# A change to a kernel

A Trainium2 kernel in Tile for eight cores. Each change is traced through the code before it is run; then its result is given, and at the end why.

## The inputs

From the reference program:

~~~python
D_MODEL = 1024
BATCH = 1
SEQ = 1024
DEPTH = 1
SSM_EXPAND = 2
SSM_D_INNER = SSM_EXPAND * D_MODEL
SSM_HEAD_DIM = 64
SSM_HEADS = SSM_D_INNER // SSM_HEAD_DIM
SSM_GROUPS = 8
SSM_STATE = 128
SSM_CONV = 4
SSM_CHUNK = 256
SSM_XBC = SSM_D_INNER + 2 * SSM_GROUPS * SSM_STATE
SC_WIDTH = D_MODEL
SC_CONV = 3
D_IN_PROJ = SSM_D_INNER + SSM_XBC + SSM_HEADS + 4 * SC_WIDTH
SPLIT_Z = SSM_D_INNER
SPLIT_XBC = SPLIT_Z + SSM_XBC
SPLIT_DT = SPLIT_XBC + SSM_HEADS
SPLIT_SCB = SPLIT_DT + SC_WIDTH
SPLIT_SCC = SPLIT_SCB + SC_WIDTH
SPLIT_SCX = SPLIT_SCC + SC_WIDTH
N_BRANCH = 2
DN_ALPHA = (2 * DEPTH) ** 0.25
DN_BETA = (8 * DEPTH) ** -0.25
LN_EPS = 1e-5
RMS_EPS = 1e-5
DT_MIN = 1e-3
DT_MAX = 1e-1
kernel_name = "hybrid_ssd_shortconv_gated_merge"
_drawn_inputs = setup_float32
def setup_float32(seed: int = 0) -> dict:
    key = jax.random.key(0)
    ks = jax.random.split(key, 20)
    f32 = jnp.float32
    nrm = lambda k, shape, sc: jax.random.normal(k, shape, f32) * sc
    u_dt = jax.random.uniform(ks[7], (DEPTH, SSM_HEADS), f32)
    dt0 = jnp.exp(u_dt * (math.log(DT_MAX) - math.log(DT_MIN)) + math.log(DT_MIN))
    dt_bias = dt0 + jnp.log(-jnp.expm1(-dt0))
    return {
        "x": nrm(ks[0], (BATCH, SEQ, D_MODEL), 1.0),
        "c": nrm(ks[1], (BATCH, D_MODEL), 1.0),
        "w_mod": nrm(ks[2], (DEPTH, D_MODEL, 3 * D_MODEL), 0.5 * D_MODEL ** -0.5),
        "b_mod": nrm(ks[3], (DEPTH, 3 * D_MODEL), 0.01),
        "w_in": nrm(ks[4], (DEPTH, D_MODEL, D_IN_PROJ), D_MODEL ** -0.5),
        "conv_ssm_w": nrm(ks[5], (DEPTH, SSM_CONV, SSM_XBC), SSM_CONV ** -0.5),
        "conv_ssm_b": nrm(ks[6], (DEPTH, SSM_XBC), 0.01),
        "dt_bias": dt_bias,
        "a_log": jnp.log(jax.random.uniform(ks[8], (DEPTH, SSM_HEADS), f32, 1.0, 16.0)),
        "d_skip": 1.0 + nrm(ks[9], (DEPTH, SSM_HEADS), 0.1),
        "ssm_norm_w": 1.0 + nrm(ks[10], (DEPTH, SSM_D_INNER), 0.1),
        "conv_sc_w": nrm(ks[11], (DEPTH, SC_CONV, SC_WIDTH), SC_CONV ** -0.5),
        "w_branch_a": nrm(ks[12], (DEPTH, SSM_D_INNER, D_MODEL), DN_BETA * SSM_D_INNER ** -0.5),
        "w_branch_b": nrm(ks[13], (DEPTH, SC_WIDTH, D_MODEL), DN_BETA * SC_WIDTH ** -0.5),
        "w_gate": nrm(ks[14], (DEPTH, D_MODEL, N_BRANCH * D_MODEL), D_MODEL ** -0.5),
        "b_gate": nrm(ks[15], (DEPTH, N_BRANCH * D_MODEL), 0.01),
        "w_out": nrm(ks[16], (DEPTH, D_MODEL, D_MODEL), DN_BETA * D_MODEL ** -0.5),
        "ln_g": 1.0 + nrm(ks[17], (DEPTH, D_MODEL), 0.1),
        "ln_b": nrm(ks[18], (DEPTH, D_MODEL), 0.01),
    }
def setup_float32(seed=0):
    import zlib
    import numpy as np
    out = dict(_drawn_inputs(seed))
    spreads = {}
    factors = {'b_mod': 8.0,
     'conv_ssm_b': 8.0,
     'd_skip': 8.0,
     'ssm_norm_w': 6.386,
     'b_gate': 30.065,
     'ln_b': 5.848}
    for name, (base, spread) in spreads.items():
        noise = np.random.default_rng([zlib.crc32(name.encode()), seed]).standard_normal(out[name].shape)
        drawn = base * np.exp(spread * noise) if base else spread * noise
        out[name] = __import__('jax').numpy.asarray(drawn.astype(out[name].dtype))
    for name, factor in factors.items():
        out[name] = (out[name] * factor).astype(out[name].dtype)
    return out
def setup_inputs():
    return {k: jnp.asarray(v).astype(jnp.bfloat16) for k, v in setup_float32(0).items()}
~~~

## The kernel

This version passes the check below. Lines that stand in the diff are not repeated here, as marked.

~~~python
from concourse import mybir
import concourse.bass as bass
from concourse.libnrt import logical_to_physical_core_id, PhysicalAddress, get_fabric
A = mybir.AluOpType
AF = mybir.ActivationFunctionType
# ... lines 6 to 18 stand in the diff
        "ssm_norm_w": (None, ALLC),
        "conv_sc_w": (None, None, ALLC),
    }
def core_address(logical, node):
    return PhysicalAddress.from_phys(
        logical_to_physical_core_id(logical, node, trn_type="TRN2"), node_id=node)
def route_mask(a, b):
    return get_fabric().get_dma_mask(a.rid, int(a.se_id), b.rid, int(b.se_id))
def kernel(tc, ins, outs):
# ... lines 28 to 71 stand in the diff
            SY.dma_start(out=rows[8:12, :], in_=cw[:, bass.ds(pid * 128 + 2048, 128)])
            SY.dma_start(out=rows[12:16, :], in_=cw[:, bass.ds(pid * 128 + 3072, 128)])
# ... lines 74 to 129 stand in the diff
                hvv = work("rs_h", [128, 8], F32)
                t = work("rs_t", [128, 8], F32)
                V.tensor_scalar(sh[:, 0:n], v.bitcast(I32), 1, None, op0=A.logical_shift_right)
                V.tensor_scalar(y[:, 0:n], sh[:, 0:n], -1, 0x5F3759DF, op0=A.mult, op1=A.add)
                V.tensor_scalar(hvv[:, 0:n], v, -0.5, None, op0=A.mult)
                yf = y[:, 0:n].bitcast(F32)
                for _ in range(iters):
                    V.tensor_tensor(t[:, 0:n], yf, yf, op=A.mult)
# ... lines 138 to 202 stand in the diff
            act = [keep(f"act{t}", [128, 1024]) for t in range(4)]
            cx = keep("cx", [128, 1026])
            for t in range(4):
                P.memset(raw[t][:, 0:3], 0.0)
            P.memset(cx[:, 0:2], 0.0)
# ... lines 208 to 247 stand in the diff
                scc = b512()
                S.activation(scc[:], pc[:], AF.Copy)
# ... lines 250 to 259 stand in the diff
                    nxt = b512()
                    V.scalar_tensor_tensor(nxt[:], cx[:, o + k:o + k + 512], scw[:, k:k + 1], acc[:],
                                           op0=A.mult, op1=A.add)
                    acc = nxt
                gv = b512()
                V.tensor_tensor(gv[:], g1[:], acc[:], op=A.mult)
# ... lines 266 to 288 stand in the diff
                na = work("na", [128, 8, 4], F32)
                V.scalar_tensor_tensor(na[:], dtv[:], -1.0, dtv[:], op0=A.mult, op1=A.min)
# ... lines 291 to 328 stand in the diff
                S.activation(xb[:], ptr[:], AF.Copy)
                x4 = xb[:, 0:2, :].rearrange("p a (b c) -> p (a b) c", c=64)
                xdt = work("xdt", [128, 4, 64])
                V.tensor_tensor(xdt[:], x4, hb(dth[:, j, :]), op=A.mult)
                xw = work("xw", [128, 4, 64])
# ... lines 334 to 345 stand in the diff
                y1 = work("y1", [128, 4, 64])
                if j > 0:
                    T.matmul(py[:, 1], act[3][:, cs], states[-1][:], start=True, stop=True)
                    y0 = work("y0", [128, 4, 64])
                    V.tensor_tensor(y0[:], py[:, 1], hb(edt[:, 0, j, :]), op=A.mult)
                    P.tensor_tensor(xd[:], y0[:], xd[:], op=A.add)
                    V.tensor_tensor(y1[:], py[:, 0], xd[:], op=A.add)
                else:
                    V.tensor_tensor(y1[:], py[:, 0], xd[:], op=A.add)
                if j < 7:
                    psn = ps("cs", [128, 4, 64])
                    T.matmul(psn[:], xb[:, 2, :], xw[:], start=True, stop=True)
                    st = work("state", [128, 4, 64], bufs=3)
                    if j > 0:
                        sd = work("sd", [128, 4, 64], F32, bufs=1)
                        P.tensor_tensor(sd[:], states[-1][:], hb(edt[:, 1, j, :]), op=A.mult)
                        V.tensor_tensor(st[:], psn[:], sd[:], op=A.add)
                    else:
# ... lines 364 to 380 stand in the diff
                    for c in range(2):
# ... lines 382 to 468 stand in the diff
                return ot
            def store(cg, h, ot):
                recv = cg.sems[h]
                for arm in tc.SwitchCoreId([POOL]):
                    node = arm.node_id_4
                    r = arm.logical % 8
                    base = arm.logical - r
                    root = core_address(base, node)
                    cg.remote_dma(fin[h][:, r, :], ot[:], remote_sem=recv, pid=root.pnc, routing_id=root.rid,
                                  dma_engine_mask=route_mask(arm.pa, root))
                    if r == 0:
                        total = sum(bin(route_mask(core_address(base + q, node), root)).count("1")
                                    for q in range(8))
                        cg.wait_inc(recv, total, acquire=[fin[h]])
                od = outs[0][0].rearrange("(h r t) (c f) -> h c t r f", h=2, r=8, c=2)
                for c in range(2):
# ... lines 485 to 490 stand in the diff
~~~

## The check

Each version is built for the chip and then run in the instruction-level simulator with its race detector on. The run must end, and the outputs must be finite and agree with the reference within bounds. A version can fail by a data race, a semaphore race, a deadlock, NaN or inf, wrong values, a read of memory that it has not written, or a refusal by the build. The simulator fills memory that was never written with NaN and refuses most reads of bytes that still belong to an earlier tile. Tile gives a tile its slot at its first write; tiles of one tag take their slots in the order in which the code first writes them, while other ready work may be reordered; a deadlock over slots is found when the kernel is built. The race detector takes semaphore waits and drains, with what follows from them, as order. Queue order serves between TensorE's matmuls and transposes, except in the row-tile case below; on another engine it does not order a compute instruction's write after an earlier compute instruction's read, whatever the distance. It also counts as data races, when nothing orders them, two engines on one PSUM bank and 32-partition quadrant, reads included; two matmuls from different row tiles of one tiling mode into one bank and quadrant; and two Pool instructions in which different Q7 cores both read or both write the same 16 partitions, the cores being counted from each operand's start partition. A wait on an engine's compute instruction covers its earlier compute instructions. Most reads of SBUF or PSUM bytes last written under another tensor's name are refused, padding included.

## Change 1, to the kernel above

~~~diff
--- before.py
+++ after.py
@@ -6,13 +6,15 @@
 BF = mybir.dt.bfloat16
 F32 = mybir.dt.float32
 I32 = mybir.dt.int32
+AX = mybir.AxisListType
+SP = mybir.EngineType.SP
 POOL = mybir.EngineType.Pool
 ALPHA = 2.0 ** 0.25
 ALLC = ("core_a", "core_b", "hbm")
 def input_shard_spec():
     return {
-        "w_mod": (None, None, ALLC),
-        "b_mod": (None, ALLC),
+        "c": (None, ALLC),
+        "w_mod": (None, ALLC, None),
         "dt_bias": (None, ALLC),
         "a_log": (None, ALLC),
         "d_skip": (None, ALLC),
@@ -28,44 +30,55 @@
     nc = tc.nc
     groups = [list(range(8))]
     V, S, P, T, SY = nc.vector, nc.scalar, nc.gpsimd, nc.tensor, nc.sync
+    def after(a, b, sync=True):
+        kind = mybir.DependencyClass.Sync if sync else mybir.DependencyClass.NoSync
+        tc.add_manual_dep(a.ins, b.ins.name, mybir.DependencyInfo(kind, mybir.DependencyReason.DATA))
     with tc.sbuf_pool(name="keep", bufs=1) as kp, \
             tc.sbuf_pool(name="work", bufs=2) as wp, \
-            tc.psum_pool(name="ps", bufs=1) as pp:
+            tc.psum_pool(name="ps", bufs=1) as pp, \
+            tc.manual_schedule(engines={SP}):
         def keep(name, shape, dt=BF):
             return kp.tile(shape, dt, name=name)
         def work(name, shape, dt=BF, bufs=2):
             return wp.tile(shape, dt, name=name, tag=name, bufs=bufs)
-        def ps(tag, shape, dt=F32, bufs=1):
-            return pp.tile(shape, dt, name="p_" + tag, tag=tag, bufs=bufs)
-        modall = keep("modall", [128, 8, 3], F32)
+        def ps(tag, shape, dt=F32):
+            return pp.tile(shape, dt, name="p_" + tag, tag=tag, bufs={"mm": 3, "tr": 2, "cs": 2, "y": 1}[tag])
+        modall = keep("modall", [128, 8, 16], F32)
+        gatall = keep("gatall", [128, 8, 8], F32)
+        uT = [keep(f"uT{h}", [128, 8, 512]) for h in range(2)]
         yrecv = [keep(f"yrecv{h}", [128, 8, 192]) for h in range(2)]
         wa = keep("wa", [128, 16, 1024])
         wo = keep("wo", [128, 8, 1024])
         win = keep("win", [128, 10240])
         fin = [win[:, 4096 * h:4096 * h + 4096].rearrange("p (r f) -> p r f", r=8) for h in range(2)]
-        shared = [modall[:]] + [t[:] for t in yrecv]
-        with tc.collective(replica_groups=groups, shared_outs=shared, sems=3) as cc:
-            cb = keep("cb", [11, 128])
-            S.dma_start(out=cb[0:8, :], in_=ins["c"][0].rearrange("(k f) -> k f", f=128))
-            S.dma_start(out=cb[8:11, :], in_=ins["b_mod"][0].rearrange("(k f) -> k f", f=128))
-            xt = [wa[:, i, :] for i in range(8)]
-            def load_x(i):
-                SY.dma_start(out=xt[i], in_=ins["x"][0, 128 * i:128 * i + 128, :])
-            wmod = wo[:, 0:3, :].rearrange("p a b -> p (a b)").rearrange("p (k n) -> p k n", k=8)
-            load_x(0)
-            for q in range(2):
-                SY.dma_start(out=wmod[:, 4 * q:4 * q + 4, :],
-                             in_=ins["w_mod"][0].rearrange("(k p) n -> p k n", p=128)[:, 4 * q:4 * q + 4, :])
-            for i in range(1, 4):
-                load_x(i)
+        shared = [modall[:], gatall[:]] + [t[:] for t in uT + yrecv]
+        with tc.collective(replica_groups=groups, shared_outs=shared, sems=6) as cc:
+            def broadcast(slot, out, src, **kw):
+                inc = cc.remote_dma_broadcast_einops(out, src, remote_sem=cc.sems[slot], **kw)
+                cc.wait_inc(cc.sems[slot], inc, acquire=[out])
+            gather_all = dict(repeat="R p f -> S p R f")
+            wmod = wo[:, 0:3, :].rearrange("p a b -> p (a b)")
+            xo = keep("xo", [128, 1024])
+            ccol = keep("ccol", [128, 1])
+            S.dma_start(out=wmod[:, 0:1024], in_=ins["w_mod"][0, :, 0:1024])
+            S.dma_start(out=ccol[:], in_=ins["c"].rearrange("o p -> p o"))
+            S.dma_start(out=wmod[:, 1024:2048], in_=ins["w_mod"][0, :, 1024:2048])
+            rows2 = keep("rows2", [45, 128])
+            S.dma_start(out=rows2[0:24, :], in_=ins["b_mod"][0].rearrange("(k f) -> k f", f=128))
+            S.dma_start(out=rows2[24:40, :], in_=ins["b_gate"][0].rearrange("(k f) -> k f", f=128))
+            S.dma_start(out=rows2[40:43, :], in_=ins["conv_sc_w"][0])
+            S.dma_start(out=rows2[43:45, :], in_=ins["ssm_norm_w"][0].rearrange("(k f) -> k f", f=128))
             pid = SY.partition_id()
+            for h in range(2):
+                SY.dma_start(out=xo[64 * h:64 * h + 64, :], in_=ins["x"][0, bass.ds(pid * 64 + 512 * h, 64), :])
             win_d = ins["w_in"][0].rearrange("(k p) n -> p k n", p=128)
             def load_win(off, base, n):
                 t = win[:, off:off + 8 * n].rearrange("p (k n) -> p k n", k=8)
-                SY.dma_start(out=t, in_=win_d[:, :, bass.ds(pid * n + base, n)])
-                return t
-            w_xs = load_win(0, 2048, 256)
-            rows = keep("rows", [41, 128])
+                return t, SY.dma_start(out=t, in_=win_d[:, :, bass.ds(pid * n + base, n)])
+            w_xs, _ = load_win(0, 2048, 256)
+            w_dt = keep("w_dt", [128, 8, 4])
+            SY.dma_start(out=w_dt[:], in_=win_d[:, :, bass.ds(pid * 4 + 6144, 4)])
+            rows = keep("rows", [20, 128])
             cw, cbi = ins["conv_ssm_w"][0], ins["conv_ssm_b"][0]
             for t in range(2):
                 SY.dma_start(out=rows[4 * t:4 * t + 4, :], in_=cw[:, bass.ds(pid * 256 + 128 * t, 128)])
@@ -74,56 +87,20 @@
             SY.dma_start(out=rows[16:18, :], in_=cbi[bass.ds(pid * 256, 256)].rearrange("(k f) -> k f", f=128))
             SY.dma_start(out=rows[18:19, :], in_=cbi[bass.ds(pid * 128 + 2048, 128)].unsqueeze(0))
             SY.dma_start(out=rows[19:20, :], in_=cbi[bass.ds(pid * 128 + 3072, 128)].unsqueeze(0))
-            SY.dma_start(out=rows[20:23, :], in_=ins["conv_sc_w"][0])
-            SY.dma_start(out=rows[23:25, :], in_=ins["ssm_norm_w"][0].rearrange("(k f) -> k f", f=128))
-            SY.dma_start(out=rows[25:41, :], in_=ins["b_gate"][0].rearrange("(k f) -> k f", f=128))
-            w_B = load_win(2048, 4096, 128)
-            w_C = load_win(3072, 5120, 128)
-            for i in range(4, 8):
-                load_x(i)
-            w_dt = keep("w_dt", [128, 8, 4])
-            SY.dma_start(out=w_dt[:], in_=win_d[:, :, bass.ds(pid * 4 + 6144, 4)])
             hv = keep("hv", [128, 12])
             for q, nm in enumerate(("dt_bias", "a_log", "d_skip")):
-                SY.dma_start(out=hv[:, 4 * q:4 * q + 4], in_=ins[nm][0:1, :].broadcast_to([128, 4]))
-            w_z = load_win(4096, 0, 256)
-            w_sc = [load_win(6144 + 1024 * q, 6176 + 1024 * q, 128) for q in range(4)]
-            wg = keep("wg", [128, 8, 2048])
-            wgd = ins["w_gate"][0].rearrange("(k p) n -> p k n", p=128)
-            for q in range(8):
-                SY.dma_start(out=wg[:, :, 256 * q:256 * q + 256], in_=wgd[:, :, 256 * q:256 * q + 256])
-            wb = keep("wb", [128, 8, 1024])
-            wbd = ins["w_branch_b"][0].rearrange("(k p) n -> p k n", p=128)
-            for q in range(4):
-                SY.dma_start(out=wb[:, 2 * q:2 * q + 2, :], in_=wbd[:, 2 * q:2 * q + 2, :])
-            xres = [keep(f"xres{h}", [128, 512]) for h in range(2)]
-            lng = keep("lng", [128, 512])
-            lnb = keep("lnb", [128, 512])
-            for c in range(2):
-                cs = slice(512 * c, 512 * c + 512)
-                for h in range(2):
-                    SY.dma_start(out=xres[h][64 * c:64 * c + 64, :],
-                                 in_=ins["x"][0, bass.ds(pid * 64 + 512 * h, 64), cs])
-                SY.dma_start(out=lng[64 * c:64 * c + 64, :], in_=ins["ln_g"][0:1, cs].broadcast_to([64, 512]))
-                SY.dma_start(out=lnb[64 * c:64 * c + 64, :], in_=ins["ln_b"][0:1, cs].broadcast_to([64, 512]))
+                S.dma_start(out=hv[:, 4 * q:4 * q + 4], in_=ins[nm][0:1, :].broadcast_to([128, 4]))
             ident = keep("ident", [128, 128])
             triu = keep("triu", [128, 128])
             slow = keep("slow", [128, 128])
             ones = keep("ones", [128, 128])
-            triq = keep("triq", [128, 128])
+            eps = keep("eps", [128, 1], F32)
             P.memset(ones[:], 1.0)
             def select(dst, src, op, step=1):
                 P.affine_select(out=dst, in_=src, pattern=[[step, 128]], compare_op=op, fill=0.0,
                                 base=0, channel_multiplier=-step)
             select(ident[:], ones[:], A.is_equal)
-            select(triu[:], ones[:], A.is_ge)
-            select(slow[:], ones[:], A.is_gt, -1)
-            P.tensor_scalar(triq[:], triu[:], 0.25, None, op0=A.mult)
-            pair = keep("pair", [128, 128], F32)
-            P.memset(pair[:], 0.0)
-            for base in (0, 64, -64):
-                P.affine_select(out=pair[:], in_=pair[:], pattern=[[1, 128]], compare_op=A.not_equal,
-                                fill=1.0 / 1024, base=base, channel_multiplier=-1)
+            V.memset(eps[:], 1e-5)
             def rsqrt(v, n, iters=2):
                 sh = work("rs_sh", [128, 8], I32)
                 y = work("rs_y", [128, 8], I32)
@@ -138,65 +115,87 @@
                     V.tensor_tensor(t[:, 0:n], t[:, 0:n], hvv[:, 0:n], op=A.mult)
                     V.scalar_tensor_tensor(yf, t[:, 0:n], 1.5, yf, op0=A.add, op1=A.mult)
                 return yf
-            p_cb = ps("tr", [128, 11], BF, bufs=2)
-            T.transpose(p_cb[:], cb[:], ident[0:11, 0:11])
-            ccol = keep("ccol", [128, 8])
-            V.tensor_copy(ccol[:], p_cb[:, 0:8])
-            bmod = keep("bmod", [128, 3], F32)
-            V.tensor_copy(bmod[:], p_cb[:, 8:11])
-            p_mod = ps("cs", [128, 3])
-            for i in range(3):
+            p_mod = ps("cs", [128, 24])
+            modv = keep("modv", [128, 24], F32)
+            for j in range(16):
+                T.matmul(p_mod[:, j:j + 1], wmod[:, 128 * j:128 * j + 128], ccol[:], start=True, stop=True)
+            modv_i = V.tensor_copy(modv[:, 0:16], p_mod[:, 0:16])
+            broadcast(0, modall[:], modv[:, 0:16], **gather_all)
+            st = keep("ln_st", [128, 12], F32)
+            mv = keep("ln_mv", [128, 2], F32)
+            r = keep("ln_r", [128, 1], F32)
+            for q in range(2):
+                V.bn_stats(st[:, 6 * q:6 * q + 6], xo[:, 512 * q:512 * q + 512])
+            V.bn_aggr(mv[:], st[:])
+            S.activation(r[:], mv[:, 1:2], AF.Ln, bias=eps[:])
+            S.activation(r[:], r[:], AF.Exp, scale=-0.5)
+            xn = keep("xn", [128, 1024])
+            for q in range(2):
+                V.tensor_scalar(xn[:, 512 * q:512 * q + 512], xo[:, 512 * q:512 * q + 512], mv[:, 0:1], r[:],
+                                op0=A.subtract, op1=A.mult)
+            pt = ps("tr", [128, 8, 128], BF)
+            for k in range(8):
+                T.transpose(pt[:, k, :], xn[:, 128 * k:128 * k + 128], ident[:])
+            p_r2 = ps("tr", [128, 45], BF)
+            T.transpose(p_r2[:], rows2[:], ident[0:45, 0:45])
+            col2 = keep("col2", [128, 45], F32)
+            V.tensor_copy(col2[:], p_r2[:])
+            V.tensor_scalar(col2[:, 8:16], col2[:, 8:16], 1.0, None, op0=A.add)
+            scw, nrm = col2[:, 40:43], col2[:, 43:45]
+            bgb = keep("bgb", [128, 16])
+            V.tensor_copy(bgb[:], col2[:, 24:40])
+            ss_ = keep("ss_", [128, 16], F32)
+            V.tensor_reduce(ss_[:], modall[:].rearrange("p r f -> p f r"), axis=AX.X, op=A.add)
+            V.tensor_tensor(ss_[:], ss_[:], col2[:, 0:16], op=A.add)
+            usend = keep("usend", [128, 2, 8, 64])
+            last_u = None
+            for h in range(2):
                 for k in range(8):
-                    T.matmul(p_mod[:, i:i + 1], wmod[:, k, 128 * i:128 * i + 128], ccol[:, k:k + 1],
-                             start=k == 0, stop=k == 7)
-            modv = keep("modv", [128, 3], F32)
-            V.tensor_tensor(modv[:], p_mod[:], bmod[:], op=A.add)
-            inc = cc.remote_dma_broadcast_einops(modall[:], modv[:], remote_sem=cc.sems[0], repeat="R p f -> S p R f")
-            cc.wait_inc(cc.sems[0], inc, acquire=[modall[:]])
-            mflat = modall[:].rearrange("p a b -> p (a b)")
-            sc1 = keep("sc1", [128, 8], F32)
-            shf = keep("shf", [128, 8], F32)
-            gat = keep("gat", [128, 8], F32)
-            V.tensor_scalar(sc1[:], mflat[:, 8:16], 1.0, None, op0=A.add)
-            V.tensor_copy(shf[:], mflat[:, 0:8])
-            V.tensor_copy(gat[:], mflat[:, 16:24])
-            uT = [keep(f"uT{h}", [128, 8, 512]) for h in range(2)]
-            def layer_norm(h):
-                mv = work("ln_mv", [128, 4, 2], F32)
-                xh = [wa[:, 8 + 4 * h + i, :] for i in range(4)]
-                for i in range(4):
-                    st = work("ln_st", [128, 12], F32)
-                    x_ = xt[4 * h + i]
-                    V.bn_stats(st[:, 0:6], x_[:, 0:512])
-                    V.bn_stats(st[:, 6:12], x_[:, 512:1024])
-                    V.bn_aggr(mv[:, i, :], st[:])
-                    ve = work("ln_ve", [128, 1], F32)
-                    V.tensor_scalar(ve[:], mv[:, i, 1:2], 1e-5, None, op0=A.add)
-                    r = rsqrt(ve[:], 1)
-                    nm = work("ln_nm", [128, 1], F32)
-                    V.scalar_tensor_tensor(nm[:], mv[:, i, 0:1], -1.0, r, op0=A.mult, op1=A.mult)
-                    S.activation(xh[i], x_, AF.Identity, scale=r, bias=nm[:])
-                for kk in range(4):
-                    pt = ps("tr", [128, 2, 512], BF, bufs=2)
-                    for i in range(4):
-                        for q in range(2):
-                            k = 2 * kk + q
-                            T.transpose(pt[:, q, 128 * i:128 * i + 128], xh[i][:, 128 * k:128 * k + 128], ident[:])
-                    for q in range(2):
-                        k = 2 * kk + q
-                        if q == 0:
-                            V.tensor_scalar(uT[h][:, k, :], pt[:, q, :], sc1[:, k:k + 1], shf[:, k:k + 1],
-                                            op0=A.mult, op1=A.add)
-                        else:
-                            S.activation(uT[h][:, k, :], pt[:, q, :], AF.Identity,
-                                         scale=sc1[:, k:k + 1], bias=shf[:, k:k + 1])
-            layer_norm(0)
-            p_rows = ps("tr", [128, 41], BF, bufs=2)
-            T.transpose(p_rows[:], rows[:], ident[0:41, 0:41])
-            col = keep("col", [128, 41], F32)
+                    src = pt[:, k, 64 * h:64 * h + 64]
+                    if k % 3 != 2:
+                        last_u = V.tensor_scalar(usend[:, h, k, :], src, ss_[:, 8 + k:9 + k], ss_[:, k:k + 1],
+                                                 op0=A.mult, op1=A.add)
+                    else:
+                        S.activation(usend[:, h, k, :], src, AF.Identity, scale=ss_[:, 8 + k:9 + k],
+                                     bias=ss_[:, k:k + 1])
+                broadcast(1 + h, uT[h][:], usend[:, h].rearrange("p k t -> p (k t)"), **gather_all)
+            uv = [u[:].rearrange("p r (k t) -> p r k t", t=64) for u in uT]
+            w_B, ld = load_win(2048, 4096, 128)
+            after(ld, modv_i)
+            w_C, ld = load_win(3072, 5120, 128)
+            after(ld, last_u)
+            w_z, _ = load_win(4096, 0, 256)
+            w_sc = [load_win(6144 + 1024 * q, 6176 + 1024 * q, 128)[0] for q in range(4)]
+            wg = keep("wg", [128, 8, 2048])
+            wgd = ins["w_gate"][0].rearrange("(k p) n -> p k n", p=128)
+            SY.dma_start(out=wmod[:, 2048:3072], in_=ins["w_mod"][0, :, 2048:3072])
+            for q in range(8):
+                SY.dma_start(out=wg[:, :, 256 * q:256 * q + 256], in_=wgd[:, :, 256 * q:256 * q + 256])
+            wb = keep("wb", [128, 8, 1024])
+            wbd = ins["w_branch_b"][0].rearrange("(k p) n -> p k n", p=128)
+            for q in range(4):
+                SY.dma_start(out=wb[:, 2 * q:2 * q + 2, :], in_=wbd[:, 2 * q:2 * q + 2, :])
+            wad = ins["w_branch_a"][0].rearrange("(k p) n -> p k n", p=128)
+            for q in range(8):
+                SY.dma_start(out=wa[:, 2 * q:2 * q + 2, :], in_=wad[:, 2 * q:2 * q + 2, :])
+            for j in range(16, 24):
+                T.matmul(p_mod[:, j:j + 1], wmod[:, 128 * j:128 * j + 128], ccol[:], start=True, stop=True)
+            V.tensor_copy(modv[:, 16:24], p_mod[:, 16:24])
+            wod = ins["w_out"][0].rearrange("(k p) n -> p k n", p=128)
+            for q in range(4):
+                SY.dma_start(out=wo[:, 2 * q:2 * q + 2, :], in_=wod[:, 2 * q:2 * q + 2, :])
+            lng = keep("lng", [128, 512])
+            lnb = keep("lnb", [128, 512])
+            for c in range(2):
+                cs = slice(512 * c, 512 * c + 512)
+                SY.dma_start(out=lng[64 * c:64 * c + 64, :], in_=ins["ln_g"][0:1, cs].broadcast_to([64, 512]))
+                SY.dma_start(out=lnb[64 * c:64 * c + 64, :], in_=ins["ln_b"][0:1, cs].broadcast_to([64, 512]))
+            select(triu[:], ones[:], A.is_ge)
+            select(slow[:], ones[:], A.is_gt, -1)
+            p_rows = ps("tr", [128, 20], BF)
+            T.transpose(p_rows[:], rows[:], ident[0:20, 0:20])
+            col = keep("col", [128, 20], F32)
             V.tensor_copy(col[:], p_rows[:])
-            scw = keep("scw", [128, 3], F32)
-            V.tensor_scalar(scw[:], col[:, 20:23], 0.5, None, op0=A.mult)
             cxw = [[col[:, 4 * t + k:4 * t + k + 1] for k in range(4)] for t in range(4)]
             cxb = [col[:, 16 + t:17 + t] for t in range(4)]
             raw = [keep(f"raw{t}", [128, 515]) for t in range(4)]
@@ -208,40 +207,45 @@
             wx = [w_xs[:, :, 0:128], w_xs[:, :, 128:256], w_B, w_C]
             zg = keep("zg", [128, 8, 256])
             ysend = [keep(f"ysend{h}", [128, 8, 3, 64]) for h in range(2)]
-            def b512():
-                return work("b512", [128, 512], bufs=6)
+            silu_gate = []
+            def silu(out, in_):
+                i = S.activation(out, in_, AF.Silu)
+                for g in silu_gate:
+                    after(i, g, sync=False)
+                return i
+            def b512(tag="b512", bufs=8):
+                return work(tag, [128, 512], bufs=bufs)
             def proj(w, h):
-                p = ps("mm", [128, 512], bufs=3)
+                p = ps("mm", [128, 512])
                 for k in range(8):
-                    T.matmul(p[:], w[:, k, :], uT[h][:, k, :], start=k == 0, stop=k == 7)
+                    T.matmul(p[:], w[:, k, :], uv[h][:, :, k, :], start=k == 0, stop=k == 7)
                 return p
-            def proj_x(t, h):
-                o = 512 * h
+            def conv_x(t, h):
                 p = proj(wx[t], h)
                 if h:
                     P.tensor_copy(raw[t][:, 0:3], raw[t][:, 512:515])
                 S.activation(raw[t][:, 3:515], p[:], AF.Copy)
                 acc = b512()
-                V.tensor_scalar(acc[:], raw[t][:, 0:512], cxw[t][0], cxb[t], op0=A.mult, op1=A.add)
-                for k in range(1, 4):
+                S.activation(acc[:], p[:], AF.Identity, scale=cxw[t][3], bias=cxb[t])
+                pr = b512("pr", 2)
+                P.tensor_scalar(pr[:], raw[t][:, 0:512], cxw[t][0], None, op0=A.mult)
+                for k in (2, 1):
                     nxt = b512()
                     V.scalar_tensor_tensor(nxt[:], raw[t][:, k:k + 512], cxw[t][k], acc[:],
                                            op0=A.mult, op1=A.add)
                     acc = nxt
-                th = b512()
-                S.activation(th[:], acc[:], AF.Tanh, scale=0.5)
-                V.scalar_tensor_tensor(act[t][:, o:o + 512], th[:], 1.0, acc[:], op0=A.add, op1=A.mult)
+                nxt = b512()
+                V.tensor_tensor(nxt[:], acc[:], pr[:], op=A.add)
+                return nxt
             def proj_z(h):
                 for q in range(2):
-                    p = ps("mm", [128, 2, 256], bufs=3)
+                    p = ps("mm", [128, 2, 256])
                     for i in range(2):
-                        tt = 256 * q + 128 * i
+                        tt = 4 * q + 2 * i
                         for k in range(8):
-                            T.matmul(p[:, i, :], uT[h][:, k, tt:tt + 128], w_z[:, k, :], start=k == 0, stop=k == 7)
-                    th = b512()
-                    S.activation(th[:], p[:].rearrange("p a b -> p (a b)"), AF.Tanh, scale=0.5)
+                            T.matmul(p[:, i, :], uv[h][:, tt:tt + 2, k, :], w_z[:, k, :], start=k == 0, stop=k == 7)
                     j = 4 * h + 2 * q
-                    V.scalar_tensor_tensor(zg[:, j:j + 2, :], th[:].rearrange("p (a b) -> p a b", a=2), 1.0, p[:], op0=A.add, op1=A.mult)
+                    silu(zg[:, j:j + 2, :], p[:])
             def proj_sc(h):
                 o = 512 * h
                 pc = proj(w_sc[1], h)
@@ -250,10 +254,8 @@
                 px = proj(w_sc[2], h)
                 V.tensor_tensor(cx[:, 2 + o:2 + o + 512], px[:], scc[:], op=A.mult)
                 pg = proj(w_sc[3], h)
-                th = b512()
-                S.activation(th[:], pg[:], AF.Tanh, scale=0.5)
                 g1 = b512()
-                V.scalar_tensor_tensor(g1[:], th[:], 1.0, pg[:], op0=A.add, op1=A.mult)
+                silu(g1[:], pg[:])
                 acc = b512()
                 V.tensor_scalar(acc[:], cx[:, o:o + 512], scw[:, 0:1], None, op0=A.mult)
                 for k in range(1, 3):
@@ -266,23 +268,17 @@
                 pb = proj(w_sc[0], h)
                 V.tensor_tensor(ysend[h][:, :, 2, :], pb[:].rearrange("p (s t) -> p s t", t=64),
                                 gv[:].rearrange("p (s t) -> p s t", t=64), op=A.mult)
-            for t in (2, 3, 0, 1):
-                proj_x(t, 0)
-            layer_norm(1)
-            wad = ins["w_branch_a"][0].rearrange("(k p) n -> p k n", p=128)
-            for q in range(8):
-                SY.dma_start(out=wa[:, 2 * q:2 * q + 2, :], in_=wad[:, 2 * q:2 * q + 2, :])
-            wod = ins["w_out"][0].rearrange("(k p) n -> p k n", p=128)
-            for q in range(4):
-                SY.dma_start(out=wo[:, 2 * q:2 * q + 2, :], in_=wod[:, 2 * q:2 * q + 2, :])
+            L = keep("L", [128, 8, 4, 128])
             def decays():
                 p = ps("cs", [128, 8, 4])
                 for j in range(8):
                     for k in range(8):
-                        T.matmul(p[:, j, :], uT[j // 4][:, k, 128 * (j % 4):128 * (j % 4) + 128], w_dt[:, k, :],
+                        T.matmul(p[:, j, :], uv[j // 4][:, 2 * (j % 4):2 * (j % 4) + 2, k, :], w_dt[:, k, :],
                                  start=k == 0, stop=k == 7)
                 hvf = keep("hvf", [128, 12], F32)
                 V.tensor_copy(hvf[:], hv[:])
+                ea = keep("ea", [128, 4], F32)
+                S.activation(ea[:], hvf[:, 4:8], AF.Exp)
                 dtv = keep("dtv", [128, 8, 4], F32)
                 bc = lambda ap: ap.unsqueeze(1).broadcast_to([128, 8, 4])
                 V.tensor_tensor(dtv[:], p[:], bc(hvf[:, 0:4]), op=A.add)
@@ -291,38 +287,37 @@
                 S.activation(na[:], na[:], AF.Exp)
                 S.activation(na[:], na[:], AF.Ln, bias=1.0)
                 V.scalar_tensor_tensor(dtv[:], dtv[:], 0.0, na[:], op0=A.max, op1=A.add)
-                ea = keep("ea", [128, 4], F32)
-                S.activation(ea[:], hvf[:, 4:8], AF.Exp)
-                V.tensor_scalar(ea[:], ea[:], -1.0, None, op0=A.mult)
                 am = keep("am", [128, 8, 4])
-                V.tensor_tensor(am[:], dtv[:], bc(ea[:]), op=A.mult)
-                dth = keep("dth", [128, 8, 4])
-                V.tensor_scalar(dth[:], dtv[:], 0.5, None, op0=A.mult)
-                dsk = keep("dsk", [128, 4])
-                V.tensor_scalar(dsk[:], hvf[:, 8:12], 0.5, None, op0=A.mult)
-                p2 = ps("cs", [128, 3, 8, 4])
-                for q, m in enumerate((triu, ones, slow)):
-                    T.matmul(p2[:, q], m[:], am[:], start=True, stop=True)
-                edt = keep("edt", [128, 3, 8, 4], F32)
-                S.activation(edt[:], p2[:], AF.Exp)
-                V.tensor_scalar(edt[:, 0], edt[:, 0], 0.25, None, op0=A.mult)
-                tob = keep("tob", [128, 8, 4])
-                V.tensor_copy(tob[:], edt[:, 2])
-                return am, dth, dsk, edt, tob
-            am, dth, dsk, edt, tob = decays()
+                V.scalar_tensor_tensor(am[:], dtv[:], -1.0, bc(ea[:]), op0=A.mult, op1=A.mult)
+                rhs = []
+                for j in range(8):
+                    rh = work("rh", [128, 4, 128], bufs=3)
+                    (V if j < 5 else P).tensor_tensor(
+                        rh[:], triu[:].unsqueeze(1).broadcast_to([128, 4, 128]),
+                        am[:, j, :].unsqueeze(2).broadcast_to([128, 4, 128]), op=A.mult)
+                    pseg = ps("cs", [128, 4, 128])
+                    T.matmul(pseg[:], slow[:], rh[:], start=True, stop=True)
+                    last = S.activation(L[:, j], pseg[:], AF.Exp)
+                    if j == 0:
+                        dth = keep("dth", [128, 8, 4])
+                        V.tensor_copy(dth[:], dtv[:])
+                        dsk = keep("dsk", [128, 4])
+                        V.tensor_copy(dsk[:], hvf[:, 8:12])
+                        p2 = ps("tr", [128, 3, 8, 4])
+                        for q, m in enumerate((triu, ones, slow)):
+                            T.matmul(p2[:, q], m[:], am[:], start=True, stop=True)
+                        edt = keep("edt", [128, 3, 8, 4], F32)
+                        S.activation(edt[:], p2[:], AF.Exp)
+                        tob = keep("tob", [128, 8, 4])
+                        V.tensor_copy(tob[:], edt[:, 2])
+                silu_gate.append(last)
+                return dth, dsk, edt, tob
             states = [None]
             def hb(ap, n=64):
                 return ap.unsqueeze(2).broadcast_to([128, 4, n])
             def ssd_chunk(j, ybuf, ss, jj):
                 cs = slice(128 * j, 128 * j + 128)
-                rh = work("rh", [128, 4, 128])
-                P.tensor_tensor(rh[:], triu[:].unsqueeze(1).broadcast_to([128, 4, 128]), hb(am[:, j, :], 128),
-                                op=A.mult)
-                pseg = ps("seg", [128, 4, 128])
-                T.matmul(pseg[:], slow[:], rh[:], start=True, stop=True)
-                L = work("L", [128, 4, 128])
-                S.activation(L[:], pseg[:], AF.Exp)
-                ptr = ps("tr", [128, 3, 128], BF, bufs=2)
+                ptr = ps("tr", [128, 3, 128], BF)
                 for q, t in enumerate((0, 1, 2)):
                     T.transpose(ptr[:, q, :], act[t][:, cs], ident[:])
                 xb = work("xb", [128, 3, 128])
@@ -334,12 +329,12 @@
                 P.tensor_tensor(xw[:], xdt[:], hb(tob[:, j, :]), op=A.mult)
                 xd = work("xd", [128, 4, 64])
                 P.tensor_tensor(xd[:], x4, hb(dsk[:]), op=A.mult)
-                pcs = ps("cs", [128, 3, 128])
-                T.matmul(pcs[:, 0, :], act[2][:, cs], act[3][:, cs], start=True, stop=True)
+                pcs = ps("cs", [128, 128])
+                T.matmul(pcs[:], act[2][:, cs], act[3][:, cs], start=True, stop=True)
                 cbm = work("cbm", [128, 128])
-                V.tensor_tensor(cbm[:], pcs[:, 0, :], triq[:], op=A.mult)
+                V.tensor_tensor(cbm[:], pcs[:], triu[:], op=A.mult)
                 M = work("M", [128, 4, 128])
-                V.tensor_tensor(M[:], L[:], cbm[:].unsqueeze(1).broadcast_to([128, 4, 128]), op=A.mult)
+                V.tensor_tensor(M[:], L[:, j], cbm[:].unsqueeze(1).broadcast_to([128, 4, 128]), op=A.mult)
                 py = ps("y", [128, 2, 4, 64])
                 for h in range(4):
                     T.matmul(py[:, 0, h, :], M[:, h, :], xdt[:, h, :], start=True, stop=True)
@@ -364,17 +359,17 @@
                         V.tensor_copy(st[:], psn[:])
                     states.append(st)
                 V.tensor_tensor(ybuf[:, jj, :], y1[:].rearrange("p a b -> p (a b)"), zg[:, j, :], op=A.mult)
-                sq = work("sq", [128, 512], bufs=1)
-                S.activation(sq[:, 0:256], ybuf[:, jj, :], AF.Square, accum_out=ss[:, jj:jj + 1])
+                sq = work("sq", [128, 256], bufs=1)
+                S.activation(sq[:], ybuf[:, jj, :], AF.Square, accum_out=ss[:, jj:jj + 1])
             def ssd(h):
                 ybuf = work("ybuf", [128, 4, 256], bufs=1)
                 ss = work("ss", [128, 4], F32)
                 for jj in range(4):
                     ssd_chunk(4 * h + jj, ybuf, ss, jj)
                 ve = work("ss_e", [128, 4], F32)
-                V.tensor_scalar(ve[:], ss[:], 1.0 / 256, 4e-5, op0=A.mult, op1=A.add)
+                V.tensor_scalar(ve[:], ss[:], 1.0 / 256, 1e-5, op0=A.mult, op1=A.add)
                 r = rsqrt(ve[:], 4)
-                pt = ps("tr", [128, 2, 512], BF, bufs=2)
+                pt = ps("tr", [128, 2, 512], BF)
                 for jj in range(4):
                     yn = work("yn", [128, 256])
                     V.tensor_scalar(yn[:], ybuf[:, jj, :], r[:, jj:jj + 1], None, op0=A.mult)
@@ -382,87 +377,98 @@
                         T.transpose(pt[:, c, 128 * jj:128 * jj + 128], yn[:, 128 * c:128 * c + 128], ident[:])
                 for c in range(2):
                     S.activation(ysend[h][:, :, c, :], pt[:, c, :].rearrange("p (s t) -> p s t", t=64),
-                                 AF.Copy, scale=col[:, 23 + c:24 + c])
+                                 AF.Copy, scale=nrm[:, c:c + 1])
             def exchange(h):
-                inc = cc.remote_dma_broadcast_einops(
-                    yrecv[h][:], ysend[h][:].rearrange("p s c t -> p s (c t)"), remote_sem=cc.sems[1 + h],
-                    rearrange="R P S F -> S P R F")
-                cc.wait_inc(cc.sems[1 + h], inc, acquire=[yrecv[h][:]])
+                broadcast(3 + h, yrecv[h][:], ysend[h][:].rearrange("p s c t -> p s (c t)"),
+                          rearrange="R P S F -> S P R F")
+            order = (0, 1, 2, 3)
+            accs = [conv_x(t, 0) for t in order]
+            dth, dsk, edt, tob = decays()
+            for t in order:
+                silu(act[t][:, 0:512], accs[t][:])
             proj_z(0)
+            ssd(0)
+            for t in order:
+                a = conv_x(t, 1)
+                silu(act[t][:, 512:1024], a[:])
+            proj_z(1)
+            ssd(1)
             proj_sc(0)
-            ssd(0)
             exchange(0)
-            for t in (2, 3, 0, 1):
-                proj_x(t, 1)
-            proj_z(1)
             proj_sc(1)
-            ssd(1)
             exchange(1)
-            gbc = keep("gbc", [128, 512])
-            pgb = ps("mm", [128, 512], bufs=3)
+            broadcast(5, gatall[:], modv[:, 16:24], **gather_all)
+            gat = keep("gat", [128, 8], F32)
+            V.tensor_reduce(gat[:], gatall[:].rearrange("p r f -> p f r"), axis=AX.X, op=A.add)
+            V.tensor_tensor(gat[:], gat[:], col2[:, 16:24], op=A.add)
+            gbc = keep("gbc", [128, 1024])
+            for c in range(2):
+                pgb = ps("mm", [128, 4, 128])
+                for k in range(4):
+                    dg = work("dg", [128, 128])
+                    V.tensor_scalar(dg[:], ident[:], gat[:, 4 * c + k:4 * c + k + 1], None, op0=A.mult)
+                    T.matmul(pgb[:, k, :], ones[:], dg[:], start=True, stop=True)
+                S.activation(gbc[:, 512 * c:512 * c + 512], pgb[:].rearrange("p a b -> p (a b)"), AF.Copy,
+                             scale=0.5 / ALPHA)
             for k in range(8):
-                dg = work("dg", [128, 128])
-                V.tensor_scalar(dg[:], ident[:], gat[:, k:k + 1], None, op0=A.mult)
-                c = k // 4
-                T.matmul(pgb[64 * c:64 * c + 64, 128 * (k % 4):128 * (k % 4) + 128], ones[:, 0:64], dg[:],
-                         start=True, stop=True)
-            S.activation(gbc[:], pgb[:], AF.Copy, scale=0.5)
-            bgb = keep("bgb", [128, 16])
-            V.tensor_copy(bgb[:], col[:, 25:41])
-            ppid = P.partition_id()
-            def gates(h):
-                um = win[:, 9728:10240].rearrange("p (a b) -> p a b", a=8)
-                P.tensor_copy(um, uT[h][:, :, bass.ds(ppid * 64, 64)])
-                th = work("gth", [128, 16, 64])
-                for q in range(2):
-                    p = ps("mm", [128, 8, 64], bufs=3)
-                    for m in range(8):
-                        cq = 128 * (8 * q + m)
-                        for k in range(8):
-                            T.matmul(p[:, m, :], wg[:, k, cq:cq + 128], um[:, k, :], start=k == 0, stop=k == 7)
-                    V.tensor_tensor(p[:], p[:], bgb[:, 8 * q:8 * q + 8].unsqueeze(2).broadcast_to([128, 8, 64]),
-                                    op=A.add)
-                    S.activation(th[:, 8 * q:8 * q + 8, :], p[:], AF.Tanh, scale=0.5)
-                return th
-            def merge(h, th):
+                (V if k < 4 else P).tensor_tensor(wo[:, k, :], wo[:, k, :], gbc[:], op=A.mult)
+            pair = keep("pair", [128, 128], F32)
+            P.memset(pair[:], 0.0)
+            for base in (0, 64, -64):
+                P.affine_select(out=pair[:], in_=pair[:], pattern=[[1, 128]], compare_op=A.not_equal,
+                                fill=1.0 / 1024, base=base, channel_multiplier=-1)
+            th = keep("gth", [128, 16, 128])
+            for q in range(4):
+                p = ps("mm", [128, 4, 128])
+                for m in range(4):
+                    cq = 128 * (4 * q + m)
+                    for k in range(8):
+                        T.matmul(p[:, m, :], wg[:, k, cq:cq + 128], usend[:, :, k, :], start=k == 0, stop=k == 7)
+                V.tensor_tensor(p[:], p[:], bgb[:, 4 * q:4 * q + 4].unsqueeze(2).broadcast_to([128, 4, 128]),
+                                op=A.add)
+                S.activation(th[:, 4 * q:4 * q + 4, :], p[:], AF.Tanh, scale=0.5)
+            def merge(h):
+                ts = slice(64 * h, 64 * h + 64)
                 yr = yrecv[h][:].rearrange("p r (c t) -> p r c t", t=64)
-                pb = ps("mm", [128, 8, 64], bufs=3)
+                po = ps("y", [128, 512])
+                for c in range(2):
+                    T.matmul(po[64 * c:64 * c + 64, :], ident[:, ts], xo[:, 512 * c:512 * c + 512],
+                             start=True, stop=False)
+                pb = ps("mm", [128, 8, 64])
                 for m in range(8):
                     for r in range(8):
                         T.matmul(pb[:, m, :], wb[:, r, 128 * m:128 * m + 128], yr[:, r, 2, :],
                                  start=r == 0, stop=r == 7)
-                mb = win[:, 8192:8704].rearrange("p (a b) -> p a b", a=8)
-                V.scalar_tensor_tensor(mb, th[:, 8:16, :], 1.0, pb[:], op0=A.add, op1=A.mult)
-                pa = ps("mm", [128, 8, 64], bufs=3)
+                mb = work("mb", [128, 8, 64])
+                V.scalar_tensor_tensor(mb[:], th[:, 8:16, ts], 1.0, pb[:], op0=A.add, op1=A.mult)
+                pa = ps("mm", [128, 8, 64])
                 for m in range(8):
                     for k in range(16):
                         T.matmul(pa[:, m, :], wa[:, k, 128 * m:128 * m + 128], yr[:, k // 2, k % 2, :],
                                  start=k == 0, stop=k == 15)
-                ma = win[:, 8704:9216].rearrange("p (a b) -> p a b", a=8)
-                V.scalar_tensor_tensor(ma, th[:, 0:8, :], 1.0, pa[:], op0=A.add, op1=A.mult)
-                mx = win[:, 9216:9728].rearrange("p (a b) -> p a b", a=8)
-                V.tensor_tensor(mx, ma, mb, op=A.add)
-                po = ps("mm", [128, 512], bufs=3)
+                ma = work("ma", [128, 8, 64])
+                V.scalar_tensor_tensor(ma[:], th[:, 0:8, ts], 1.0, pa[:], op0=A.add, op1=A.mult)
+                mx = work("mx", [128, 8, 64])
+                V.tensor_tensor(mx[:], ma[:], mb[:], op=A.add)
                 for k in range(8):
                     for c in range(2):
                         T.matmul(po[64 * c:64 * c + 64, :], mx[:, k, :], wo[:, k, 512 * c:512 * c + 512],
-                                 start=k == 0, stop=k == 7)
-                V.tensor_tensor(po[:], po[:], gbc[:], op=A.mult)
+                                 start=False, stop=k == 7)
                 st = work("ost", [128, 2], F32)
-                rr = work("o2", [128, 512], F32, bufs=1)
-                V.scalar_tensor_tensor(rr[:], xres[h][:], ALPHA, po[:], op0=A.mult, op1=A.add, accum_out=st[:, 0:1])
-                sq = work("sq", [128, 512], bufs=1)
-                S.activation(sq[:], rr[:], AF.Square, accum_out=st[:, 1:2])
+                rr = work("o2", [128, 512], bufs=1)
+                V.tensor_scalar(rr[:], po[:], 1.0, None, op0=A.mult, op1=A.add, accum_out=st[:, 0:1])
+                sq = work("osq", [128, 512], bufs=1)
+                S.activation(sq[:], po[:], AF.Square, accum_out=st[:, 1:2])
                 pst = ps("cs", [128, 2])
                 T.matmul(pst[:], pair[:], st[:], start=True, stop=True)
                 ms = work("oms", [128, 2], F32)
                 V.tensor_copy(ms[:], pst[:])
                 var = work("ovar", [128, 1], F32)
                 V.scalar_tensor_tensor(var[:], ms[:, 0:1], ms[:, 0:1], ms[:, 1:2], op0=A.mult, op1=A.subtract)
-                V.tensor_scalar(var[:], var[:], -1.0, 1e-5, op0=A.mult, op1=A.add)
+                V.tensor_scalar(var[:], var[:], -1.0, 1e-5 / ALPHA ** 2, op0=A.mult, op1=A.add)
                 r = rsqrt(var[:], 1)
                 t2 = work("o3", [128, 512], bufs=1)
-                V.tensor_scalar(t2[:], rr[:], ms[:, 0:1], r, op0=A.subtract, op1=A.mult)
+                V.tensor_scalar(t2[:], po[:], ms[:, 0:1], r, op0=A.subtract, op1=A.mult)
                 V.tensor_tensor(t2[:], t2[:], lng[:], op=A.mult)
                 ot = keep(f"ot{h}", [128, 512])
                 V.tensor_tensor(ot[:], t2[:], lnb[:], op=A.add)
@@ -485,6 +491,4 @@
                     SY.dma_start(out=od[h, c], in_=fin[h][64 * c:64 * c + 64, :, :])
         with tc.collective(replica_groups=groups, shared_outs=fin, sems=2, stream="gather") as cg:
             for h in range(2):
-                th = gates(h)
-                ot = merge(h, th)
-                store(cg, h, ot)
+                store(cg, h, merge(h))
~~~

### Trace

1. The diff, hunk by hunk.
 - Header and shard spec: `c` and `w_mod` are sharded over the contraction dimension and `b_mod` is whole. `AX` and `SP` are added.
 - Pools: `ps` takes its slots from `{"mm": 3, "tr": 2, "cs": 2, "y": 1}`, and SP is scheduled by hand. `modall` becomes [128,8,16]; `gatall` is new; `uT` is a shared output; `sems=6`.
 - Loads: `xo` replaces the eight `load_x` and `xres`; `rows2` [45,128] joins `rows` [20,128].
 - Prologue: split modulation product, local layer norm into `xn`, `usend`, three broadcasts.
 - Projections: `uv` views, `Silu`, `b512` with 8 slots, new tag `pr`.
 - Decays: `L` is kept for all 8 chunks; `rh` has 3 slots.
 - SSD: scale factors removed, `pcs` and `sq` narrowed.
 - Tail: gate folded into `wo`, `gth` kept, `mb`, `ma`, `mx` moved from `win` to work tiles, `po` in tag "y", new `osq`.

2. Modulation. Each core holds 128 rows of `w_mod`. `p_mod[:, j:j+1]` is a single matmul with `start=True, stop=True`, so no group is left open. `modall` [p,R,16] is summed over R, then `col2[:, 0:16]` is added: columns 0 to 7 are shift, 8 to 15 scale, with 1.0 already in the scale bias. Rows 0:24, 24:40, 40:43 and 43:45 fill `rows2` exactly. The values agree.

3. Is columns 16:24 of `p_mod` fed in time? `wmod[:, 2048:3072]` is loaded before those matmuls, and the `wo` loads that overwrite `wmod` come after them in code. In SP's fixed order the third `wmod` load precedes the `wo` loads, so the wait for the matmuls points backwards. `after(ld, modv_i)` needs only Scalar-queue loads; `after(ld, last_u)` needs the first broadcast, which no later SP load feeds. No cycle appears.

4. Token order. `uv[h][:, :, k, :]` gives 8 by 64 columns, token 64r+t, or 512. `proj_z` at q=0,i=0 uses r=0,1; at q=1,i=1 it uses r=6,7. `decays` at j=0, 3 and 7 uses r=0,1, then 6,7 of half 0, then 6,7 of half 1. Each is 128 tokens in order.

5. PSUM. The tags take 3+2+2+1 = 8 banks. LN `pt` is 8·128·2 = 2048 bytes, `py` is 2·4·64·4 = 2048, and `po` is 2048. `p_mod` holds one "cs" slot until `V.tensor_copy(modv[:, 16:24], ...)`, written before `decays`. `po` in merge 1 waits for the `t2` read of merge 0, whose `pst` matmul is earlier on TensorE. There is no slot cycle.

6. Could `start=False` on `po` lose the residual? The identity matmul with `start=True` covers partitions 0–63, then 64–127. As the Trainium skill says, a starting matmul clears its bank only on the quadrants it writes, so the second leaves the first half's bits set. Later groups use "mm" banks. The residual is kept.

7. Arithmetic. `Silu` replaces a form twice as large, so dropping 0.5, 0.25 and the 4e-5 epsilon matches. The gate's 0.5/ALPHA goes into `wo`, the residual has weight 1, and epsilon is divided by ALPHA². `ident[:, ts]` selects `xo` rows 64h to 64h+63, the tokens of that half. The fourth convolution tap is taken from `p`, the first in `pr`, the others from `raw`: four taps in all.

8. `b512` with 8 slots: one `conv_x` writes four of them in turn, acc, k=2, k=1 and the sum. Before the fourth call three results are held, and its chain has at most two live at once. It advances.

9. SBUF: does everything still fit? The passing version was packed: its `xt` lay in `wa`, and `um`, `mb`, `ma`, `mx` in `win`. Sum of that version per partition, rounding each tile to 32 bytes: large kept tiles 175,520, small kept 1,472, large work 33,792, small work 1,152, together 211,936. The Trainium skill gives 224 KiB active less 16 KiB of descriptor scratch, about 208 KiB usable. It fitted with about 1 KiB to spare.

10. The new kept tiles, in bytes:
 - `modall` 512, `gatall` 256, `uT` 16,384, `yrecv` 6,144, `wa` 32,768, `wo` 16,384, `win` 20,480: 92,928.
 - `xo` 2,048, rows 512, four masks 1,024, `xn` 2,048, `usend` 2,048: 100,608.
 - `wg` 32,768, `wb` 16,384, `lng`/`lnb` 2,048: 151,808.
 - `raw` 4,224, `act` 8,192, `cx` 2,080, `zg` 4,096, `ysend` 6,144: 176,544.
 - `L` 8·4·128·2 = 8,192, `gbc` 2,048, `pair` 512, `gth` 4,096, `ot` 2,048: 193,440.
 - Small tiles about 1,632: 195,072.

11. The new work tiles: `b512` 8,192, `pr` 2,048, `rh` 3,072, `xb` 1,536, `xdt`/`xw`/`xd` 3,072, `y0`/`y1` 2,048, `state` 1,536, `sd` 1,024, `cbm` 512, `M` 2,048, `sq` 512, `ybuf` 2,048, `yn` 1,024, `dg` 512, `mb`/`ma`/`mx` 6,144, `o2`/`osq`/`o3` 3,072: 38,400, plus about 832 small. The total is 234,304.

12. That is 21,312 bytes above 212,992, and 4,928 above even the full 229,376 of active memory. Cross-check by difference: added are 8,192 (`L`), 6,144 (`mb`, `ma`, `mx`), 6,144 (`xo`, `xn`, `usend`), 4,096 (`gth`), 2,048 (`b512`), 2,048 (`pr`) and smaller ones; removed are `xres`, the work `gth`, work `L`, `triq` and halves of `o2` and `sq`. The net is near 22 KiB, which agrees.

13. Does anything reduce it? Every `keep` name is its own tag with `bufs=1` in one pool open for the whole kernel, and without `offset=` tags share slots only with the same tag. So `xn` or `L` would not give its bytes to `mb`. Only an allocator that reuses dead tiles across tags would fit this, and the printed code shows none: the aliases `wmod` and `fin` are cut by hand.

14. Remaining new operands. `V.tensor_scalar(rr[:], po[:], 1.0, None, op0=A.mult, op1=A.add, accum_out=...)` accumulates into an F32 `st`; the Trainium skill does not say how `op1` is read there. Pool touches only SBUF in `pr`, `rh` and the `wo` scaling. `fin` over `win` is entered after all projections, as its collective stands last.

15. Forecast: the dataflow, banks and semaphores hold on the printed lines. The certain-looking fault is space: about 229 KiB per partition asked for, against 208 usable. It would be met at allocation, before any instruction runs, so the build is expected to refuse the kernel. The doubt left is whether slots of finished tiles are reused across tags.

Verdict before the run: the build refuses it (chance of passing: 30 in 100).

### Result

The version was refused by the build.

~~~text
AssertionError: matmul: the stationary operand (lhsT) lowers to [[4096, 128], [512, 2], [1, 64]], which must be a [K, M] pattern with exactly one free dimension (got 3 dims including the partition dim); slice or rearrange lhsT so its free dims merge (the compiler back end: "RHS AP can only have one free dimension")
~~~

## Trying a fix

The message refuses a stationary operand with two free dims, `[512, 2]` and `[1, 64]`, after the partition dim `[4096, 128]`. `uT` holds 8·512 = 4096 elements per partition, and `uv` views them as r, k, t: one r step is 512, and t has 64 elements. `uv[j // 4][:, 2 * (j % 4):2 * (j % 4) + 2, k, :]` in `decays` spans two r blocks. Tokens 63 and 64 are not adjacent there, so the dims cannot merge. `decays()` is called before `proj_z(0)`, whose `uv[h][:, tt:tt + 2, k, :]` has the same shape. The switch from contiguous `uT` slices to `uv` as lhsT set it off; in `proj`, `uv` is the moving operand. A repair can give each matmul one block of 64 tokens and put the two results in partitions 0–63 and 64–127. That keeps the exchanged layout and needs no copy, so both places are split so.

~~~diff
--- before.py
+++ after.py
@@ -243,6 +243,8 @@
                     for i in range(2):
                         tt = 4 * q + 2 * i
-                        for k in range(8):
-                            T.matmul(p[:, i, :], uv[h][:, tt:tt + 2, k, :], w_z[:, k, :], start=k == 0, stop=k == 7)
+                        for a in range(2):
+                            for k in range(8):
+                                T.matmul(p[64 * a:64 * a + 64, i, :], uv[h][:, tt + a, k, :], w_z[:, k, :],
+                                         start=k == 0, stop=k == 7)
                     j = 4 * h + 2 * q
                     silu(zg[:, j:j + 2, :], p[:])
@@ -273,7 +275,8 @@
                 p = ps("cs", [128, 8, 4])
                 for j in range(8):
-                    for k in range(8):
-                        T.matmul(p[:, j, :], uv[j // 4][:, 2 * (j % 4):2 * (j % 4) + 2, k, :], w_dt[:, k, :],
-                                 start=k == 0, stop=k == 7)
+                    for a in range(2):
+                        for k in range(8):
+                            T.matmul(p[64 * a:64 * a + 64, j, :], uv[j // 4][:, 2 * (j % 4) + a, k, :],
+                                     w_dt[:, k, :], start=k == 0, stop=k == 7)
                 hvf = keep("hvf", [128, 12], F32)
                 V.tensor_copy(hvf[:], hv[:])
~~~

Each stationary slice becomes 128 partitions by 64 adjacent elements, and output partition 64a+t still holds token 64(r+a)+t. The halves start at partitions 0 and 64, as `po` already does, and each group closes before the next opens in its quadrants. The patch adds no tile. The main risk is a fault that this refusal hid: the trace's space count of 234,304 bytes against about 208 KiB stands, and allocation may not have been reached yet. Chance of passing: 36 in 100.

The patched version was refused by the build.

~~~text
ValueError: Not enough space for pool "work" with 38.3125 kb per partition, max_allocated=0 in MemoryType.SB. There was 17.34375 kb per partition left
Pool allocated at kernel.py:37
~~~

### A second try, on top of the first

The first fault is gone: the lhsT refusal no longer shows, and the space fault it hid does. Steps 9 to 12 found it. The message gives pool "work" 38.3125 kb, or 39,232 bytes, exactly step 11's 38,400 plus 832, with 17.34375 kb, or 17,760 bytes, left. So 21,472 bytes are missing. The change's new kept tiles, with `pr`, `rh` and the merge tiles in "work", set it off. A repair can place short-lived values in kept tiles idle at that time. `xn` (2,048) goes into `wa` before its load. `rh` (3,072) takes second halves of `act`, and `pr` (2,048) the second half of `zg`, both not yet written. After `ssd(1)`, `L` and `act` take `gth` (4,096), `gbc` (2,048), `mb`, `ma`, `mx` (6,144) and `o2`, `osq`, `o3` (3,072). That frees 22,528 bytes.

~~~diff
--- before.py
+++ after.py
@@ -130,5 +130,5 @@
             S.activation(r[:], mv[:, 1:2], AF.Ln, bias=eps[:])
             S.activation(r[:], r[:], AF.Exp, scale=-0.5)
-            xn = keep("xn", [128, 1024])
+            xn = wa[:, 0, :]
             for q in range(2):
                 V.tensor_scalar(xn[:, 512 * q:512 * q + 512], xo[:, 512 * q:512 * q + 512], mv[:, 0:1], r[:],
@@ -228,6 +228,7 @@
                 acc = b512()
                 S.activation(acc[:], p[:], AF.Identity, scale=cxw[t][3], bias=cxb[t])
-                pr = b512("pr", 2)
-                P.tensor_scalar(pr[:], raw[t][:, 0:512], cxw[t][0], None, op0=A.mult)
+                zo = 4 + 2 * (t % 2)
+                pr = zg[:, zo:zo + 2, :].rearrange("p a b -> p (a b)")
+                P.tensor_scalar(pr, raw[t][:, 0:512], cxw[t][0], None, op0=A.mult)
                 for k in (2, 1):
                     nxt = b512()
@@ -236,5 +237,5 @@
                     acc = nxt
                 nxt = b512()
-                V.tensor_tensor(nxt[:], acc[:], pr[:], op=A.add)
+                V.tensor_tensor(nxt[:], acc[:], pr, op=A.add)
                 return nxt
             def proj_z(h):
@@ -295,10 +296,10 @@
                 rhs = []
                 for j in range(8):
-                    rh = work("rh", [128, 4, 128], bufs=3)
+                    rh = act[j % 3][:, 512:1024].rearrange("p (a b) -> p a b", a=4)
                     (V if j < 5 else P).tensor_tensor(
-                        rh[:], triu[:].unsqueeze(1).broadcast_to([128, 4, 128]),
+                        rh, triu[:].unsqueeze(1).broadcast_to([128, 4, 128]),
                         am[:, j, :].unsqueeze(2).broadcast_to([128, 4, 128]), op=A.mult)
                     pseg = ps("cs", [128, 4, 128])
-                    T.matmul(pseg[:], slow[:], rh[:], start=True, stop=True)
+                    T.matmul(pseg[:], slow[:], rh, start=True, stop=True)
                     last = S.activation(L[:, j], pseg[:], AF.Exp)
                     if j == 0:
@@ -405,5 +406,5 @@
             V.tensor_reduce(gat[:], gatall[:].rearrange("p r f -> p f r"), axis=AX.X, op=A.add)
             V.tensor_tensor(gat[:], gat[:], col2[:, 16:24], op=A.add)
-            gbc = keep("gbc", [128, 1024])
+            gbc = act[0]
             for c in range(2):
                 pgb = ps("mm", [128, 4, 128])
@@ -421,5 +422,5 @@
                 P.affine_select(out=pair[:], in_=pair[:], pattern=[[1, 128]], compare_op=A.not_equal,
                                 fill=1.0 / 1024, base=base, channel_multiplier=-1)
-            th = keep("gth", [128, 16, 128])
+            th = L[:, 0:4].rearrange("p a b c -> p (a b) c")
             for q in range(4):
                 p = ps("mm", [128, 4, 128])
@@ -443,6 +444,7 @@
                         T.matmul(pb[:, m, :], wb[:, r, 128 * m:128 * m + 128], yr[:, r, 2, :],
                                  start=r == 0, stop=r == 7)
-                mb = work("mb", [128, 8, 64])
-                V.scalar_tensor_tensor(mb[:], th[:, 8:16, ts], 1.0, pb[:], op0=A.add, op1=A.mult)
+                hs = slice(512 * h, 512 * h + 512)
+                mb, ma, mx = [act[i][:, hs].rearrange("p (a b) -> p a b", a=8) for i in (1, 2, 3)]
+                V.scalar_tensor_tensor(mb, th[:, 8:16, ts], 1.0, pb[:], op0=A.add, op1=A.mult)
                 pa = ps("mm", [128, 8, 64])
                 for m in range(8):
@@ -450,8 +452,6 @@
                         T.matmul(pa[:, m, :], wa[:, k, 128 * m:128 * m + 128], yr[:, k // 2, k % 2, :],
                                  start=k == 0, stop=k == 15)
-                ma = work("ma", [128, 8, 64])
-                V.scalar_tensor_tensor(ma[:], th[:, 0:8, ts], 1.0, pa[:], op0=A.add, op1=A.mult)
-                mx = work("mx", [128, 8, 64])
-                V.tensor_tensor(mx[:], ma[:], mb[:], op=A.add)
+                V.scalar_tensor_tensor(ma, th[:, 0:8, ts], 1.0, pa[:], op0=A.add, op1=A.mult)
+                V.tensor_tensor(mx, ma, mb, op=A.add)
                 for k in range(8):
                     for c in range(2):
@@ -459,8 +459,7 @@
                                  start=False, stop=k == 7)
                 st = work("ost", [128, 2], F32)
-                rr = work("o2", [128, 512], bufs=1)
-                V.tensor_scalar(rr[:], po[:], 1.0, None, op0=A.mult, op1=A.add, accum_out=st[:, 0:1])
-                sq = work("osq", [128, 512], bufs=1)
-                S.activation(sq[:], po[:], AF.Square, accum_out=st[:, 1:2])
+                rr, sq, t2 = [L[:, i].rearrange("p a b -> p (a b)") for i in (4, 5, 6)]
+                V.tensor_scalar(rr, po[:], 1.0, None, op0=A.mult, op1=A.add, accum_out=st[:, 0:1])
+                S.activation(sq, po[:], AF.Square, accum_out=st[:, 1:2])
                 pst = ps("cs", [128, 2])
                 T.matmul(pst[:], pair[:], st[:], start=True, stop=True)
@@ -471,9 +470,8 @@
                 V.tensor_scalar(var[:], var[:], -1.0, 1e-5 / ALPHA ** 2, op0=A.mult, op1=A.add)
                 r = rsqrt(var[:], 1)
-                t2 = work("o3", [128, 512], bufs=1)
-                V.tensor_scalar(t2[:], po[:], ms[:, 0:1], r, op0=A.subtract, op1=A.mult)
-                V.tensor_tensor(t2[:], t2[:], lng[:], op=A.mult)
+                V.tensor_scalar(t2, po[:], ms[:, 0:1], r, op0=A.subtract, op1=A.mult)
+                V.tensor_tensor(t2, t2, lng[:], op=A.mult)
                 ot = keep(f"ot{h}", [128, 512])
-                V.tensor_tensor(ot[:], t2[:], lnb[:], op=A.add)
+                V.tensor_tensor(ot[:], t2, lnb[:], op=A.add)
                 return ot
             def store(cg, h, ot):
~~~

The 22,528 bytes freed cover the missing 21,472 and leave 1,056. All borrowed slices are BF and lie in kept tiles, so Tile orders their reuse; every wait points back in code, and the first SP load into `wa` waits for the `xn` transposes. `rh` keeps three places, and `pr`, `mb`, `ma` and `mx` keep two. The new risk is an overlap missed in the borrowed spans. Faults that the two build refusals hid, in values or the race detector, remain possible. Chance of passing: 60 in 100.

The patched version passed the check.

The run confirms that the split matmuls, with the tiles moved into idle kept tiles, pass; the patched version was not run on a chip. The patch cures both faults for the check and changes no arithmetic. It gives up some freedom to overlap. By the bytes they share, `gth` now waits for the reads of `L[:, 0:4]` in `ssd(0)`, and `gbc` for the transposes of `act[0]`, the last of them in `ssd(1)`. The merge values wait for the earlier reads of their own slices of `act` or `L`. No run tested a single move alone, so none is proven separately.

## Why change 1 failed

By the first message, a stationary operand may have exactly one free dimension. The kernel before the change was safe: its lhsT `uT[h][:, k, tt:tt + 128]` was one contiguous run.

The second rule is space: kept and work pools stand open together and must fit what the Trainium skill leaves after the descriptor scratch. In pools that stand open together, and without `offset=`, a tile lends no bytes to another tag unless the code slices it. Before the change, slices of `wa` and `win` held such short-lived values.

On a chip. The build refuses this version, so no program exists and nothing reaches a chip.

The trace in hindsight. Refusal by the build was forecast rightly, but the fault that came first was another.

Step 15 is false in that order: it expected the space fault to be "met at allocation, before any instruction runs", but the lhsT pattern was refused earlier in the same build. Step 4 worked out the two blocks of 64 tokens correctly but never tested them as a stationary operand, and step 14's review of new operands omits them.

The space fault was real and showed once the first was mended. Step 11's total for the work tiles is exact. Step 12's overrun of 21,312 is 160 bytes low: the second message gives 39,232 - 17,760 = 21,472. The small kept tiles on the printed lines do come to step 10's 1,632, which would leave 17,920 of 212,992 bytes for "work"; the message gives 17,760 and does not say what holds the other 160. Step 13's doubt is settled: the slots of finished tiles are not reused across tags here. In the patched version the reuse is written by hand, and it builds.

To carry over. When a change reorders a buffer that feeds matmuls, write out the lowered pattern of each slice used as lhsT and check that its free dimensions merge into one; a slice acceptable as the moving operand can be refused as the stationary one. One refusal does not clear another: a space sum that overruns still has to be mended.
